# A change to a kernel

A Trainium2 kernel in raw Bass. Each change is traced through the code before it is run; then its result is given, and at the end why.

## The inputs

From the reference program:

~~~python
D_MODEL = 1024
BATCH = 1
SEQ = 256
DEPTH = 2
CHUNK = 64
N_MIXERS = 2
N_SB_LAYERS = (DEPTH + 1) // 2
N_RG_LAYERS = DEPTH // 2
SB_HEADS = 16
SB_HEAD_DIM = D_MODEL // SB_HEADS
Q_BLOCK = 128
RG_WIDTH = D_MODEL
RG_BLOCKS = 16
RG_BLOCK_DIM = RG_WIDTH // RG_BLOCKS
RG_CONV = 4
RG_C = 8.0
D_FF = 4 * D_MODEL
EPS = 1e-6
DEPTH_2 = 1
N_META = 16
CONV_CH = 512
CONV_KERNEL = 31
RWKV_WIDTH = 512
RWKV_HEAD = 64
RWKV_HEADS = RWKV_WIDTH // RWKV_HEAD
RANK_W = 64
RANK_A = 64
RANK_G = 128
N_BRANCH = 2
SHIFT_TOTAL = 3 * RWKV_WIDTH + RANK_W + RANK_A + RANK_G
IN_SPLITS = [CONV_CH, 2 * CONV_CH, 2 * CONV_CH + SHIFT_TOTAL]
IN_TOTAL = 2 * CONV_CH + SHIFT_TOTAL + N_BRANCH * D_MODEL
RWKV_SPLITS = [RWKV_WIDTH, 2 * RWKV_WIDTH, 3 * RWKV_WIDTH, 3 * RWKV_WIDTH + RANK_W, 3 * RWKV_WIDTH + RANK_W + RANK_A]
PEER_HEADS = 8
PEER_NKEYS = 128
PEER_EXPERTS = PEER_NKEYS * PEER_NKEYS
PEER_DHALF = 128
PEER_TOPK = 16
TOK_BLOCK = 256
RMS_EPS = 1e-6
LN_EPS = 1e-5
GN_EPS = 64e-5
def setup_inputs(seed=0):
    out = dict(first_inputs(seed))
    for name, value in second_inputs(seed + 1).items():
        if name != "x":
            out[name + "_2"] = value
    return out
def setup_inputs(seed=0):
    import zlib
    import numpy as np
    out = dict(_drawn_inputs(seed))
    spreads = {}
    factors = {'rg_conv_b': 2.675,
     'rg_b_a': 53.542,
     'rg_b_x': 25.585,
     'g_mix_2': 3.629,
     'conv_b_2': 28.884,
     'conv_ln_g_2': 40.568,
     'conv_ln_b_2': 43.136,
     'w_up_2': 6.665,
     'k_k_2': 18.789,
     'k_a_2': 3.194,
     'gn_g_2': 49.368,
     'gn_b_2': 47.184,
     'g_ffn_2': 25.792,
     'g_final_2': 31.603}
    for name, (base, spread) in spreads.items():
        noise = np.random.default_rng([zlib.crc32(name.encode()), seed]).standard_normal(out[name].shape)
        drawn = base * np.exp(spread * noise) if base else spread * noise
        out[name] = __import__('jax').numpy.asarray(drawn.astype(out[name].dtype))
    for name, factor in factors.items():
        out[name] = (out[name] * factor).astype(out[name].dtype)
    return out
~~~

## The kernel

This version passes the check below. Parts that the changes do not touch are left out, as marked.

~~~python
import math
import concourse.bass as bass
from concourse import mybir
from contextlib import ExitStack
F32 = mybir.dt.float32
F32R = mybir.dt.float32r
U32 = mybir.dt.uint32
ALU = mybir.AluOpType
ACT = mybir.ActivationFunctionType
AX = mybir.AxisListType
P = 128
D = 1024
KT = D // P
SEQ = 256
META = 16
# ... lines 16 to 18 left out
HD = 64
# ... lines 20 to 23 left out
RH = RW // HD
CH = 64
# ... lines 26 to 29 left out
PH = 8
NK = 128
TOPK = 16
SEL = PH * TOPK
EPS, LN_EPS, GN_EPS = 1e-6, 1e-5, 64e-5
DECAY = -math.exp(-0.5)
LEVELS = 6
# ... lines 37 to 44 stand in the diff
N_ROW_DMAS = 27
class Plan:
    def __init__(self):
        self.n, self.at, self.uses = 0, {}, [0] * BANKS
    def add(self, name, bank=None):
        b = self.n % BANKS if bank is None else bank
        self.n += 1
        self.at[name] = (self.n, b, self.uses[b])
        self.uses[b] += 1
    def loop(self, name, rounds, banks, more=0):
        self.at[name] = (self.n, list(banks), [self.uses[b] for b in banks])
# ... lines 56 to 58 left out
def make_plan():
    plan = Plan()
# ... lines 61 to 69 left out
        for tt in range(2):
# ... lines 71 to 108 left out
    for tt in range(3):
        for s in range(3):
            plan.add(f"nat{s}_{tt}")
    for tt in range(3):
# ... lines 113 to 116 left out
        for tt in range(3):
            plan.add(f"Y{lv}_{tt}")
        for tt in range(3):
# ... lines 120 to 122 left out
    for tt in range(3):
# ... lines 124 to 152 left out
    for m in range(5):
        for j in range(4 * m, min(4 * m + 4, 2 * PH)):
            plan.add(f"pq{j}")
        if m:
            plan.add(f"sc0_{m - 1}")
    by_act = [plan.at[f"pq{j}"][1] for j in range(2 * PH - 4, 2 * PH)]
    for tt in range(2):
        for j, name in enumerate(("xn", "hn")):
            for m in range(2):
                plan.add(f"{name}{tt}_{m}", by_act[2 * j + m])
# ... lines 163 to 168 stand in the diff
                      ("up1", 16), ("down1", 16), ("w_rwkv", 7), ("w_conv", 4), ("w_gate", 8),
                      ("rwkv_out", 2), ("conv_out", 2), ("wo2", 4), ("keys", 1), ("w_q", 8)):
    SLOTS[_name] = _at
    _at += _count
# ... lines 173 to 176 left out
UNITS_OF = []
# ... lines 178 to 208 left out
    for n, (s, _, _) in enumerate(UNITS_OF):
        rel[s] = (True, n + 1)
    return rel
def build(nc, x, norm_mix, norm_mlp, mlp_w1, mlp_w2, sb_w_qkv, sb_w_o, rg_w_in, rg_conv_w,
# ... lines 213 to 217 left out
    with ctx:
        def sb(name, shape, dt=F32):
            return ctx.enter_context(nc.sbuf_tensor(name, shape, dt))
        def sem(name):
            return ctx.enter_context(nc.semaphore(name))
        plan = make_plan()
        release = make_release(plan)
        used_at = make_used_at(plan)
        bank = [ctx.enter_context(nc.psum_tensor(f"bank{b}", [P, 512], F32)) for b in range(BANKS)]
# ... lines 227 to 234 left out
        ident = sb("ident", [P, P])
# ... lines 236 to 255 left out
        def overlay(*tensors):
            made, at = [], 0
            with ExitStack() as stack:
                for t in tensors:
                    if isinstance(t, int):
                        stack.enter_context(nc.sbuf_tensor(f"gap{at}_{t}", [P, t - at], F32))
                        at = t
                        continue
                    name, *shape = t
                    made.append([stack.enter_context(nc.sbuf_tensor(f"{name}_{part}", [P, *shape], F32R))
# ... lines 266 to 268 left out
        (w_a, m_hl), _ = overlay(("w_a", UNITS, KT * P), 10240, ("m", KT, SEQ))
        (u_hl,), SPLIT_END = overlay(2 * UNITS * KT * P, ("u", FF // P, SEQ))
        (y_hl, w_d, w_c), _ = overlay(("y", 2 * RT, SEQ), SPLIT_D, ("w_d", UNITS, KT * P), SPLIT_C,
                                      ("w_c", UNITS, KT * P))
        ARENA = 27942
        arena = sb("arena", [P, ARENA])
        def area(at, *shape):
            size = math.prod(shape)
            assert at + size <= ARENA, (at, shape)
            flat = arena[:, at:at + size]
            if len(shape) == 1:
                return flat
            if len(shape) == 2:
                return flat.rearrange("p (a b) -> p a b", b=shape[1])
            return flat.rearrange("p (a b c) -> p a b c", b=shape[1], c=shape[2])
# ... lines 284 to 303 left out
        Nm, NT, X, XT, Y, MT = (area(10296 + 1536 * j, 3, RH, CH) for j in range(6))
# ... lines 305 to 309 left out
        mix, mt2, ct = area(17464, KT, SEQ), area(19512, SEQ), area(19768, RT, SEQ)
        osq, orr = area(25894, RT, SEQ), area(26918, RT, SEQ)
        keyT, pq = area(0, 2 * PH, NK), area(2048, 2 * PH, SEQ)
        hnat, fnat = area(6840, 2, D), area(8888, 2, D)
# ... lines 314 to 338 stand in the diff
            if j < 12:
                return g_arena[:, j - 8, :]
            t = (sq if j < 14 else xT)[:].rearrange("p k n -> p (k n)")
            return t[:, (j % 2) * D:(j % 2 + 1) * D]
        consts_built, pool_chain, act_chain, dve_chain = map(sem, (
            "consts_built", "pool_chain", "act_chain", "dve_chain"))
        x_loaded, rows_loaded, bd_loaded, updown_loaded, gfin_loaded = map(sem, (
            "x_loaded", "rows_loaded", "bd_loaded", "updown_loaded", "gfin_loaded"))
        w_loaded = [sem(f"w_loaded{j}") for j in range(RING)]
        group_done = sem("group_done")
        bank_free = [sem(f"bank_free{b}") for b in range(BANKS)]
        x_ready, sq_ready, mean_ready, rs_ready, h_ready = map(sem, (
            "x_ready", "sq_ready", "mean_ready", "rs_ready", "h_ready"))
        lnz_ready, sp_ready, cum_done, w_ready, o_done, u_step = map(sem, (
            "lnz_ready", "sp_ready", "cum_done", "w_ready", "o_done", "u_step"))
        h_whole, h_high, w_high, w_split, gate_high, y_high, y_split, mix_high = map(sem, (
            "h_whole", "h_high", "w_high", "w_split", "gate_high", "y_high", "y_split", "mix_high"))
        mix_split = sem("mix_split")
        lam_ready, xc_ready, ri_ready, at_ready, m_ready, mroot_ready, y_ready = map(sem, (
            "lam_ready", "xc_ready", "ri_ready", "at_ready", "m_ready", "mroot_ready", "y_ready"))
        zf_ready, kks_ready, lw_ready, kkn_ready, ksq_ready, lp_ready, p_ready, rk_ready, kb_ready = map(sem, (
            "zf_ready", "kks_ready", "lw_ready", "kkn_ready", "ksq_ready", "lp_ready", "p_ready",
            "rk_ready", "kb_ready"))
        mt_ready, yc_ready, st_ready, owk_ready, osq_ready = map(sem, (
            "mt_ready", "yc_ready", "st_ready", "owk_ready", "osq_ready"))
        cy_ready, csq_ready, cin_ready, cin_sig, yb_in, mix_ready = map(sem, (
            "cy_ready", "csq_ready", "cin_ready", "cin_sig", "yb_in", "mix_ready"))
# ... lines 366 to 374 stand in the diff
            return slice(0, TOK) if j == 5 else slice(META, TOK)
        real = slice(META, TOK)
        block = ctx.enter_context(nc.Block())
        def wait_group(eng, name):
            n, b, _ = plan.at[name]
            eng.wait_ge(group_done, n)
            return bank[b]
        def free(name):
            return bank_free[plan.at[name][1]]
        def wait_out(eng, *names):
            for name in names:
                _, b, used = plan.at[name]
                eng.wait_ge(bank_free[b], used + 1)
        def raw_unit(n):
            s, half, kind = UNITS_OF[n]
            w = wring[:, s % RING, :].rearrange("p (k n) -> p k n", n=512 if kind == "wide" else 256)
            if kind == "rows":
                return w[:, 4 * half:4 * half + 4, :]
# ... lines 393 to 398 left out
        def _(sp_):
            def load(s, src, kt, cols):
                if s >= RING:
                    is_split, n = release[s - RING]
                    sp_.wait_ge(w_split if is_split else group_done, n)
                dst = wring[:, s % RING, 0:kt * cols].rearrange("p (k n) -> p k n", n=cols)
                sp_.dma_start(dst, src).then_inc(w_loaded[s % RING], 16)
# ... lines 406 to 431 left out
            for j in range(8):
                c0 = (D if j < 4 else 0) + 256 * (j % 4)
# ... lines 434 to 451 left out
        def _(pool):
            chain = [0]
            def link(ins):
                chain[0] += 1
                ins.then_inc(pool_chain, 1)
                pool.wait_ge(pool_chain, chain[0])
# ... lines 458 to 490 left out
            hs = head_sum[:].rearrange("p (b j) -> p b j", j=HD)
# ... lines 492 to 526 left out
            g.iota(io16[:], [[1, TOPK]], base=0, channel_multiplier=0,
# ... lines 528 to 533 left out
            for s_, w in ((0, rg_w_a), (1, rg_w_x)):
                wv = w[0].rearrange("(k two) i j -> two i k j", two=2)
                for half in range(2):
                    pool.dma_start(bd[half * HD:(half + 1) * HD, s_, :, half * HD:(half + 1) * HD],
                                   wv[half]).then_inc(bd_loaded, 16)
# ... lines 539 to 567 stand in the diff
            a = nc.scalar
            def link(ins):
                chain[0] += 1
                ins.then_inc(act_chain, 1)
                act.wait_ge(act_chain, chain[0])
            def row(t, at, v, r):
                act.dma_start(rows[at:at + r, t, :], v.rearrange("(r p) -> r p", p=P)).then_inc(rows_loaded, 16)
            for v, src in enumerate((norm_mix[0], norm_mix[1], norm_mlp[0], norm_mlp[1], norm_final)):
                row(0, v * KT, src, KT)
            for v in range(CONV):
                row(0, (5 + v) * KT, rg_conv_w[0, v], KT)
            for v, src in enumerate((rg_conv_b[0], rg_b_a[0], rg_b_x[0], rg_lambda[0], g_mix[0], g_ffn[0])):
                row(0, (9 + v) * KT, src, KT)
            act.dma_start(rows[0:CK * RT, 1, :],
                          conv_w[0].rearrange("t (r p) -> (t r) p", p=P)).then_inc(rows_loaded, 16)
            for v, src in enumerate((conv_b[0], conv_ln_g[0], conv_ln_b[0], w0[0], a0[0], k_k[0], k_a[0],
# ... lines 584 to 587 left out
            def split_high(count=1):
                for n in range(split[0], split[0] + count):
                    s = UNITS_OF[n][0]
                    act.wait_ge(w_loaded[s % RING], 16 * (s // RING + 1))
                    if n >= UNITS and n not in (range(UNIT["w_gate"], UNIT["w_gate"] + UNITS)):
                        act.wait_ge(group_done, used_at[n - UNITS])
                    a.activation(unit(n, 0), raw_unit(n), ACT.Copy).then_inc(w_high, 1)
                split[0] += count
            def split_mlp(layer):
                n0 = UNIT[f"up{layer}"]
                with act.Fori(0, MLP_UNITS // 8 - 1, 1) as i:
                    for n in range(n0 + UNITS, n0 + UNITS + 8):
                        s = UNITS_OF[n][0]
                        act.wait_ge(w_loaded[s % RING], i * 16 + 16 * (s // RING + 1))
                        act.wait_ge(group_done, i * 8 + used_at[n - UNITS])
# ... lines 603 to 726 left out
            for tt in range(3):
                n = CH if tt == 0 else P
                for s_ in range(3):
                    pb = wait_group(act, f"nat{s_}_{tt}")
                    a.activation(nat[s_][0:n, tt, :], pb[0:n, :], ACT.Copy,
                                 scale=-1.0 if s_ == 2 else 1.0).then_inc(free(f"nat{s_}_{tt}"), 1)
# ... lines 733 to 738 left out
            for tt in range(3):
                n = CH if tt == 0 else P
                pb = wait_group(act, f"GV_{tt}")
                a.activation(G1[0:n, tt].rearrange("p h s -> p (h s)"), pb[0:n, :], ACT.Copy).then_inc(free(f"GV_{tt}"), 1)
            for c in range(NCH):
                p0 = CH * ((c - 1) % 2) if c else 0
                if c:
                    pb = wait_group(act, f"OA_{c}")
                    a.activation(owk[:, :, (c - 1) * CH:c * CH],
                                      pb[:, 0:RT * CH].rearrange("p (q t) -> p q t", t=CH), ACT.Copy).then_inc(free(f"OA_{c}"), 1)
                pb = wait_group(act, f"U_{c}")
                a.activation(Uc[p0:p0 + CH].rearrange("p h v -> p (h v)"), pb[p0:p0 + CH, :], ACT.Copy).then_inc(free(f"U_{c}"), 1)
# ... lines 751 to 761 left out
            a.activation(y_hl[0][:, 0:RT, :], owk, ACT.Copy).then_inc(y_high, 1)
# ... lines 763 to 768 left out
            a.activation(y_hl[0][:, RT:2 * RT, :], cy, ACT.Copy).then_inc(y_high, 1)
            gates(KT + KT // 2, KT // 2)
            split_high(UNITS)
            for m in range(KT):
                if m % 2:
                    split_high()
                act.wait_ge(mix_ready, m + 1)
                a.activation(h_hl[0][:, m, real], mix[:, m, :], ACT.Copy).then_inc(mix_high, 1)
            norm(6, whole=2, units=True)
            def finish(tt):
                act.wait_ge(y_ready2, 2 * tt + 1)
# ... lines 780 to 812 stand in the diff
            chain = [0]
            v = nc.vector
            def link(ins):
                chain[0] += 1
                ins.then_inc(dve_chain, 1)
                dve.wait_ge(dve_chain, chain[0])
            def mark(ins):
                chain[0] += 1
                ins.then_inc(dve_chain, 1)
            def settle():
                dve.wait_ge(dve_chain, chain[0])
# ... lines 824 to 827 left out
            def norm(j, gain=None, dst=hT):
# ... lines 829 to 838 left out
                for kt in range(KT):
                    ins = v.scalar_tensor_tensor(dst[:, kt, c], xT[:, kt, c], pc(gain, kt), rs[:, 0:n],
                                                 ALU.mult, ALU.mult)
                    ins.then_inc(h_whole if dst is hT else x_ready, 1)
# ... lines 843 to 1161 left out
            def split_branch(i):
                part = slice(RT * i, RT * (i + 1))
                dve.wait_ge(y_high, i + 1)
                v.tensor_tensor(y_hl[1][:, part, :], (owk, cy)[i], y_hl[0][:, part, :].bitcast(F32),
                                ALU.subtract).then_inc(y_split, 1)
# ... lines 1167 to 1192 left out
            for m in range(KT):
                dve.wait_ge(mix_high, m + 1)
                v.tensor_tensor(h_hl[1][:, m, real], mix[:, m, :], h_hl[0][:, m, real].bitcast(F32),
                                ALU.subtract).then_inc(mix_split, 1)
            residual([f"wo2{m}" for m in range(KT)])
            norm(6, 14)
            for m in range(4):
# ... lines 1200 to 1206 stand in the diff
                for r_ in range(src.shape[1]):
# ... lines 1208 to 1334 stand in the diff
            def open_bank(name):
                _, b, used = plan.at[name]
                if used:
                    pe.wait_ge(bank_free[b], used)
                return bank[b]
            def transposed(dst, src, n):
                return nc.tensor.transpose(dst, src, ident[0:n, 0:n])
            pe.wait_ge(consts_built, 1)
            pe.wait_ge(x_loaded, 32)
            for kt in range(KT):
                pb = open_bank(f"xT{kt}")
                cols = slice(kt * P, (kt + 1) * P)
                transposed(pb[:, 0:META], metanat[0:META, cols], META)
                for tt in range(2):
                    last = transposed(pb[:, META + tt * P:META + (tt + 1) * P], xnat[:, tt, cols], P)
                last.then_inc(group_done, 1)
# ... lines 1351 to 1354 left out
            transposed(pb[:, 256:256 + 10 * RT + ZT], rows[0:10 * RT + ZT, 2, :],
                       10 * RT + ZT).then_inc(group_done, 1)
            def norm(j):
                c = norm_cols(j)
                pb = open_bank(f"ms{j}")
                for kt in range(KT):
                    pe.wait_ge(sq_ready, KT * j + kt + 1)
                    last = mm(pb[:, 0:c.stop - c.start], mean_d[:], sq[:, kt, c], start=kt == 0, stop=kt == KT - 1)
                last.then_inc(group_done, 1)
# ... lines 1364 to 1373 left out
            def project(names, phase, moving, ready=None, first=0):
                for g_, name in enumerate(names):
# ... lines 1376 to 1380 left out
                    for kt in range(kts):
# ... lines 1382 to 1384 left out
                        last = products(pb[:, 0:r[0].shape[-1]],
# ... lines 1386 to 1399 left out
            for j in range(4):
                banks = [open_bank(f"v{j}_{tt}") for tt in range(2)]
                for half in range(2):
                    w = split_unit(UNIT["qkv"] + 2 * KT + 2 * j + half)
                    for tt in range(2):
                        for k in range(4):
                            kt = 4 * half + k
                            last = products(banks[tt][:, 0:256],
# ... lines 1408 to 1552 left out
            for c in range(NCH):
# ... lines 1554 to 1557 left out
                if c:
                    pe.wait_ge(st_ready, c)
                    for par_ in range(2):
                        pb = open_bank(f"SA{par_}_{c}")
                        for q in range(4):
                            last = mm(pb[r_, CH * q:CH * (q + 1)], head(kk, 2 * q + par_, c),
# ... lines 1564 to 1566 left out
                    for h in range(RH):
                        h_ = slice(HD * (h % 2), HD * (h % 2 + 1))
                        last = mm(pb[h_, CH * (h // 2):CH * (h // 2 + 1)], old[h_, h // 2, :], head(rZ, h, c),
# ... lines 1570 to 1574 left out
                for h in range(RH):
                    hc = slice(HD * h, HD * (h + 1))
                    mm(block(ps, h), nat[1][r_, tt, hc], nat[0][r_, tt, hc], start=h < 2, stop=False,
                       skip_group_check=True)
                pb = open_bank(f"U_{c}")
                pe.wait_ge(yc_ready, c + 1)
                for h in range(RH):
                    last = mm(pb[r_, CH * h:CH * (h + 1)], XT[r_, tt, h, :], Yc[r_, h, :], start=True, stop=True)
# ... lines 1583 to 1589 left out
                for h in range(RH):
                    last = mm(block(ps, h), nat[2][r_, tt, HD * h:HD * (h + 1)], Uc[r_, h, :],
                              start=False, stop=h >= RH - 2, skip_group_check=True)
                last.then_inc(group_done, 1)
                if c:
                    for h in range(RH):
                        last = mm(block(po, h), Uc[r_, h, :], G3[r_, tt - 1, h, :], start=False,
# ... lines 1597 to 1604 left out
            for name, src, ready in (("lm", cy, cy_ready), ("lv", ct, csq_ready)):
                pe.wait_ge(ready, 1)
                pb = open_bank(name)
                for m in range(RT):
                    last = mm(pb[:, 0:SEQ], mean_c[:], src[:, m, :], start=m == 0, stop=m == RT - 1)
                last.then_inc(group_done, 1)
                first = 0 if name == "lm" else KT
# ... lines 1612 to 1619 left out
            for m in range(4):
                pb = open_bank(f"key{m}")
                for j in range(4):
                    last = transposed(pb[:, j * P:(j + 1) * P], w[:, 4 * m + j, :], P)
                last.then_inc(group_done, 1)
            wait_out(pe, *[f"key{m}" for m in range(4)])
            def scores(tt, m):
                pb = open_bank(f"sc{tt}_{m}")
                wait_out(pe, *[f"pq{j}" for j in range(4 * m, 4 * m + 4)])
                for j in range(4):
                    last = mm(pb[:, j * P:(j + 1) * P], pq[:, 4 * m + j, tt * P:(tt + 1) * P],
                              keyT[:, 4 * m + j, :], start=True, stop=True)
                last.then_inc(group_done, 1)
            for m in range(5):
                if m < 4:
                    project([f"pq{j}" for j in range(4 * m, 4 * m + 4)], "w_q", h_real,
                            ready=h_wait(6) if m == 0 else None, first=4 * m)
                if m:
                    scores(0, m - 1)
            for tt in range(2):
                for name, src in (("xn", hT), ("hn", xT)):
                    for m in range(2):
                        pb = open_bank(f"{name}{tt}_{m}")
                        for j in range(4):
                            last = transposed(pb[:, j * P:(j + 1) * P],
                                              src[:, 4 * m + j, META + tt * P:META + (tt + 1) * P], P)
                        last.then_inc(group_done, 1)
# ... lines 1647 to 1666 stand in the diff
        'w_conv_out_2', 'mu_shift_2', 'w0_2', 'w_up_2', 'a0_2', 'a_up_2', 'g_up_2', 'k_k_2', 'k_a_2',
        'r_k_2', 'gn_g_2', 'gn_b_2', 'w_rwkv_out_2', 'w_o_2', 'g_ffn_2', 'w_q_2', 'sub_keys_2',
        'expert_u_2', 'expert_v_2', 'g_final_2']
def kernel(**inputs):
# ... lines 1671 to 1676 left out
    for name in _INS:
        a = _np.ascontiguousarray(inputs[name])
        arrays[f"in_{name}_dram"] = a
        args.append(nc.dram_tensor(f"in_{name}_dram", a.shape, _mybir.dt.from_np(a.dtype), kind="ExternalInput").ap())
    shape = (1, SEQ, D)
    args.append(nc.dram_tensor("out_0_dram", shape, _mybir.dt.float32, kind="ExternalOutput").ap())
# ... lines 1683 to 1685 left out
~~~

## The check

Each version is built for the chip and then run in the instruction-level simulator with its race detector on. The run must end, and the outputs must be finite and agree with the reference within bounds. A version can fail by a data race, a semaphore race, a deadlock, NaN or inf, wrong values, a read of memory that it has not written, or a refusal by the build. The simulator fills memory that was never written with NaN and refuses most reads of bytes that still belong to an earlier tile.

## Change 1, to the kernel above

~~~diff
--- before.py
+++ after.py
@@ -37,8 +37,10 @@
 RING = 4
 SLOT = 2048
 BANKS = 8
-PE_ROWS = (0, 3, 6, 8, 11, 14)
 GR = 16
+BLOCKS = 8
+BSEL = 32
+PE_SLOTS = tuple(range(1, GR, 2))
 UNITS = 4
 MLP_UNITS = 2 * 2 * FF // 256
 NEG = -3.0e38
@@ -163,6 +165,11 @@
     for m, b in enumerate(b for b in range(BANKS) if b not in by_act):
         plan.add(f"sc1_{m}", b)
     return plan
+def gather_row(b, which, r):
+    g = (2 * b + which) * BSEL + r
+    return g % GR, g // GR
+def pe_row(b, r):
+    return (b * BSEL + r) * len(PE_SLOTS) // GR
 SLOTS = {}
 _at = 0
 for _name, _count in (("qkv", 12), ("wo", 4), ("up0", 16), ("down0", 16), ("rg_in", 8), ("rg_o", 4),
@@ -314,25 +321,22 @@
         g_arena = area(10936, 4, D)
         sc, sc2 = area(15032, 2 * PH, NK), area(17080, 2 * PH, NK)
         cand, cand2 = area(19128, PH, TOPK * TOPK), area(21176, PH, TOPK * TOPK)
+        gfin = area(0, D)
         oh = cand2.rearrange("p h n -> p (h n)").rearrange("p (s k) -> p s k", k=TOPK)
         topv, topf = area(23224, 2 * PH, TOPK), area(23480, 2 * PH, TOPK)
         bv, rowf, colf, i1f, i2f = (area(23736 + 128 * j, PH, TOPK) for j in range(5))
         psm = area(24376, PH)
         gsel, dots, coef = (area(24388 + 256 * j, 2, SEL) for j in range(3))
-        dot16 = area(25156, GR)
-        coef16 = area(25172, GR)
         fsq = area(25188, 4)
         junk = area(25192, D)
         yacc = area(26216, D)
-        gfin = area(17080, D)
-        diag = area(2048, len(PE_ROWS), P)
+        diag = area(2048, len(PE_SLOTS), P)
         y_banks = [[bank[plan.at[f"{name}1_{m}"][1]] for m in range(2)] for name in ("xn", "hn")]
         io16 = sb("io16", [P, TOPK])
         topi = sb("topi", [P, 2 * PH, TOPK], U32)
         bi = sb("bi", [P, PH, TOPK], U32)
         bt, bt2 = sb("bt", [P, PH, TOPK], U32), sb("bt2", [P, PH, TOPK], U32)
         eidx = sb("eidx", [P, 2, SEL], U32)
-        eix = [sb(f"eix{h}", [P, GR], U32) for h in range(2)]
         def grow(j):
             if j < 8:
                 return wring[:, j // 2, (j % 2) * D:(j % 2 + 1) * D]
@@ -366,9 +370,9 @@
         io_ready, eidx_ready, gsel_ready, gsel_exp = map(sem, (
             "io_ready", "eidx_ready", "gsel_ready", "gsel_exp"))
         row_loaded = [sem(f"row_loaded{j}") for j in range(GR)]
-        rows_free, eix_copied, slot_seen, dot_saved, coef_copied, dots_ready, gelu_ready = map(sem, (
-            "rows_free", "eix_copied", "slot_seen", "dot_saved", "coef_copied", "dots_ready", "gelu_ready"))
-        diag_ready, pe_used, y_step = map(sem, ("diag_ready", "pe_used", "y_step"))
+        slot_free = [sem(f"slot_free{j}") for j in range(GR)]
+        slot_seen, dots_ready, gelu_ready, coef_ready, diag_ready = map(sem, (
+            "slot_seen", "dots_ready", "gelu_ready", "coef_ready", "diag_ready"))
         y_ready2, fsum_ready, fin_ready, out_written = map(sem, (
             "y_ready2", "fsum_ready", "fin_ready", "out_written"))
         def norm_cols(j):
@@ -539,29 +543,22 @@
             split_low(UNIT["rg_in"] + UNITS + 1, 3 * KT - UNITS - 1)
             split_low_mlp(1)
             split_low(UNIT["w_rwkv"], N_UNITS - UNIT["w_rwkv"])
-            for tt in range(2):
+            pool.wait_ge(group_done, plan.at["hn1_1"][0])
+            for b in range(BLOCKS):
+                tt, m = b // 4, b % 4
+                pool.wait_ge(eidx_ready, b + 1)
+                pool.sem_inc(slot_seen, 1)
                 for which, table in ((0, expert_u), (1, expert_v)):
-                    first = (2 * tt + which) * (SEL // GR)
-                    if which == 0 and tt == 0:
-                        pool.wait_ge(group_done, plan.at["hn1_1"][0])
-                    with pool.Fori(0, SEL // GR // 2, 1) as i:
-                        if which == 0:
-                            pool.wait_ge(eidx_ready, i + (4 * tt + 1))
+                    for r in range(BSEL):
+                        j, before = gather_row(b, which, r)
+                        if before:
+                            pool.wait_ge(slot_free[j], before)
                             pool.sem_inc(slot_seen, 1)
-                        for half in range(2):
-                            r16 = i * (2 * GR) + (first + half) * GR
-                            pool.wait_ge(rows_free, r16 + 1)
-                            pool.sem_inc(slot_seen, 1)
-                            g.tensor_copy(eix[half][:], eidx[:, tt, bass.ds(i * (2 * GR) + half * GR, GR)]
-                                          ).then_inc(eix_copied, 1)
-                            pool.wait_ge(eix_copied, i * 2 + (first + half + 1))
-                            for j in range(GR):
-                                pool.wait_ge(rows_free, r16 + (j + 1))
-                                pool.sem_inc(slot_seen, 1)
-                                g.indirect_dma_start(
-                                    out=grow(j), out_offset=None, in_=table[0],
-                                    in_offset=bass.IndirectOffsetOnAxis(ap=eix[half][:, j:j + 1], axis=0)
-                                ).then_inc(row_loaded[j], 16)
+                        c = BSEL * m + r
+                        g.indirect_dma_start(
+                            out=grow(j), out_offset=None, in_=table[0],
+                            in_offset=bass.IndirectOffsetOnAxis(ap=eidx[:, tt, c:c + 1], axis=0)
+                        ).then_inc(row_loaded[j], 16)
         @block.scalar
         def _(act):
             chain = [0]
@@ -780,33 +777,45 @@
                 a.activation(junk, yacc, ACT.Square, accum_out=fsq[:, 0:1]).then_inc(fsum_ready, 1)
                 act.wait_ge(y_ready2, 2 * tt + 2)
                 a.activation(fsq[:, 2:3], fsq[:, 1:2], ACT.Sqrt).then_inc(fsum_ready, 1)
+            def scores_out(m):
+                pb = wait_group(act, f"sc0_{m}")
+                a.activation(sc[:, 4 * m:4 * m + 4, :].rearrange("p a n -> p (a n)"), pb[:, :],
+                             ACT.Copy).then_inc(free(f"sc0_{m}"), 1)
             for m in range(2 * PH):
                 pb = wait_group(act, f"pq{m}")
                 if m < 2 * PH - UNITS:
                     split_high()
                 a.activation(pq[:, m, :], pb[:, 0:SEQ], ACT.Copy).then_inc(free(f"pq{m}"), 1)
+                if m % 4 == 3 and m > 3:
+                    scores_out(m // 4 - 1)
+            scores_out(3)
             for tt in range(2):
                 for dst, nm in ((fnat, "xn"), (hnat, "hn")):
                     for m in range(2):
                         pb = wait_group(act, f"{nm}{tt}_{m}")
                         a.activation(dst[:, tt, 512 * m:512 * (m + 1)], pb[:, :], ACT.Copy).then_inc(free(f"{nm}{tt}_{m}"), 1)
             wait_group(act, "sc1_3")
-            for tt in range(2):
-                for m in range(4):
-                    act.wait_ge(gsel_ready, 4 * tt + m + 1)
-                    g3 = gsel[:, tt, 2 * TOPK * m:2 * TOPK * (m + 1)]
-                    a.activation(g3, g3, ACT.Exp).then_inc(gsel_exp, 1)
-                if tt:
-                    act.wait_ge(eidx_ready, 8)
-                    act.dma_start(gfin, g_final.partition_broadcast(P)).then_inc(gfin_loaded, 16)
+            act.dma_start(gfin, g_final.partition_broadcast(P)).then_inc(gfin_loaded, 16)
+            def exponents(b):
+                act.wait_ge(gsel_ready, b + 1)
+                g3 = gsel[:, b // 4, BSEL * (b % 4):BSEL * (b % 4 + 1)]
+                a.activation(g3, g3, ACT.Exp).then_inc(gsel_exp, 1)
+            exponents(0)
+            for b in range(BLOCKS):
+                if b + 1 < BLOCKS:
+                    exponents(b + 1)
+                tt, c0 = b // 4, BSEL * (b % 4)
+                act.wait_ge(dots_ready, b + 1)
+                a.activation(coef[:, tt, c0:c0 + BSEL], dots[:, tt, c0:c0 + BSEL], ACT.Gelu).then_inc(gelu_ready, 1)
+                act.wait_ge(coef_ready, b + 1)
+                for r in range(BSEL):
+                    j, before = gather_row(b, 1, r)
+                    if j in PE_SLOTS:
+                        act.wait_ge(slot_free[j], before)
+                        a.activation(diag[:, pe_row(b, r) % len(PE_SLOTS), :], ident[:], ACT.Copy,
+                                     scale=coef[:, tt, c0 + r:c0 + r + 1]).then_inc(diag_ready, 1)
+                if b == 3:
                     finish(0)
-                act.wait_ge(dots_ready, tt + 1)
-                a.activation(coef[:, tt, :], dots[:, tt, :], ACT.Gelu).then_inc(gelu_ready, 1)
-                with act.Fori(0, SEL // GR, 1) as i:
-                    act.wait_ge(coef_copied, i + (SEL // GR * tt + 1))
-                    for k, j in enumerate(PE_ROWS):
-                        a.activation(diag[:, k, :], ident[:], ACT.Copy,
-                                     scale=coef16[:, j:j + 1]).then_inc(diag_ready, 1)
             finish(1)
         @block.vector
         def _(dve):
@@ -1200,7 +1209,7 @@
                 pb = wait_group(dve, f"key{m}")
                 v.tensor_copy(keyT[:, 4 * m:4 * m + 4, :].rearrange("p a n -> p (a n)"),
                               pb[:, :]).then_inc(free(f"key{m}"), 1)
-            def top16(vals, idx, src, rest):
+            def first8(vals, idx, src, rest):
                 for r_ in range(src.shape[1]):
                     mark(v.max(vals[:, r_, 0:8], src[:, r_, :]))
                 settle()
@@ -1208,127 +1217,134 @@
                     mark(v.max_index(idx[:, r_, 0:8], vals[:, r_, 0:8], src[:, r_, :]))
                     mark(v.match_replace(rest[:, r_, :], vals[:, r_, 0:8], src[:, r_, :], NEG))
                 settle()
-                for r_ in range(src.shape[1]):
+            def second8(vals, idx, rest):
+                for r_ in range(rest.shape[1]):
                     mark(v.max(vals[:, r_, 8:16], rest[:, r_, :]))
                 settle()
-                for r_ in range(src.shape[1]):
+                for r_ in range(rest.shape[1]):
                     mark(v.max_index(idx[:, r_, 8:16], vals[:, r_, 8:16], rest[:, r_, :]))
                 settle()
-            def choose(tt, m):
+            def choose(b, part):
+                tt, m, n = b // 4, b % 4, BSEL
                 hs, hc = slice(2 * m, 2 * m + 2), slice(4 * m, 4 * m + 4)
-                pb = wait_group(dve, f"sc{tt}_{m}")
-                link(v.tensor_copy(sc[:, hc, :].rearrange("p a n -> p (a n)"), pb[:, :]))
-                dve.sem_inc(free(f"sc{tt}_{m}"), 1)
-                top16(topv[:, hc], topi[:, hc], sc[:, hc], sc2[:, hc])
-                mark(v.tensor_copy(topf[:, hc], topi[:, hc]))
-                for h in (2 * m, 2 * m + 1):
-                    mark(v.tensor_tensor(cand[:, h, :].rearrange("p (i j) -> p i j", j=TOPK),
-                                         topv[:, 2 * h, :].unsqueeze(2).broadcast_to([P, TOPK, TOPK]),
-                                         topv[:, 2 * h + 1, :].unsqueeze(1).broadcast_to([P, TOPK, TOPK]), ALU.add))
+                if part == 0:
+                    if tt:
+                        pb = wait_group(dve, f"sc1_{m}")
+                        v.tensor_copy(sc[:, hc, :].rearrange("p a n -> p (a n)"),
+                                      pb[:, :]).then_inc(free(f"sc1_{m}"), 1)
+                    wait_out(dve, f"sc{tt}_{m}")
+                    first8(topv[:, hc], topi[:, hc], sc[:, hc], sc2[:, hc])
+                elif part == 1:
+                    second8(topv[:, hc], topi[:, hc], sc2[:, hc])
+                    mark(v.tensor_copy(topf[:, hc], topi[:, hc]))
+                    for h in (2 * m, 2 * m + 1):
+                        mark(v.tensor_tensor(cand[:, h, :].rearrange("p (i j) -> p i j", j=TOPK),
+                                             topv[:, 2 * h, :].unsqueeze(2).broadcast_to([P, TOPK, TOPK]),
+                                             topv[:, 2 * h + 1, :].unsqueeze(1).broadcast_to([P, TOPK, TOPK]),
+                                             ALU.add))
+                    settle()
+                elif part == 2:
+                    first8(bv[:, hs], bi[:, hs], cand[:, hs], cand2[:, hs])
+                    second8(bv[:, hs], bi[:, hs], cand2[:, hs])
+                elif part == 3:
+                    g3 = gsel[:, tt, :].rearrange("p (h s) -> p h s", s=TOPK)[:, hs]
+                    link(v.tensor_tensor(g3, bv[:, hs], bv[:, hs, 0:1].broadcast_to([P, 2, TOPK]), ALU.subtract))
+                    dve.sem_inc(gsel_ready, 1)
+                    mark(v.tensor_scalar(bt[:, hs], bi[:, hs], 4, None, ALU.logical_shift_right))
+                    mark(v.tensor_scalar(bt2[:, hs], bi[:, hs], TOPK - 1, None, ALU.bitwise_and))
+                    settle()
+                    mark(v.tensor_copy(rowf[:, hs], bt[:, hs]))
+                    mark(v.tensor_copy(colf[:, hs], bt2[:, hs]))
+                    settle()
+                    index_of(m, rowf, 0, i1f)
+                else:
+                    index_of(m, colf, 1, i2f)
+                    i1, i2 = (t[:, hs].rearrange("p h s -> p (h s)") for t in (i1f, i2f))
+                    link(v.scalar_tensor_tensor(i1, i1, float(NK), i2, ALU.mult, ALU.add))
+                    link(v.tensor_copy(eidx[:, tt, n * m:n * (m + 1)], i1))
+                    dve.sem_inc(eidx_ready, 1)
+            def index_of(m, src, half, dst):
+                n, hs = BSEL, slice(2 * m, 2 * m + 2)
+                o_ = oh[:, n * m:n * (m + 1), :]
+                link(v.tensor_tensor(o_, src[:, hs].rearrange("p h s -> p (h s)").unsqueeze(2).broadcast_to([P, n, TOPK]),
+                                     io16[:].unsqueeze(1).broadcast_to([P, n, TOPK]), ALU.is_equal))
+                for h in range(2):
+                    oo = o_[:, TOPK * h:TOPK * (h + 1), :]
+                    mark(v.tensor_tensor(oo, oo, topf[:, 4 * m + 2 * h + half, :].unsqueeze(1).broadcast_to(
+                        [P, TOPK, TOPK]), ALU.mult))
                 settle()
-                top16(bv[:, hs], bi[:, hs], cand[:, hs], cand2[:, hs])
-                g3 = gsel[:, tt, :].rearrange("p (h s) -> p h s", s=TOPK)[:, hs]
-                link(v.tensor_tensor(g3, bv[:, hs], bv[:, hs, 0:1].broadcast_to([P, 2, TOPK]), ALU.subtract))
-                dve.sem_inc(gsel_ready, 1)
-                mark(v.tensor_scalar(bt[:, hs], bi[:, hs], 4, None, ALU.logical_shift_right))
-                mark(v.tensor_scalar(bt2[:, hs], bi[:, hs], TOPK - 1, None, ALU.bitwise_and))
-                settle()
-                mark(v.tensor_copy(rowf[:, hs], bt[:, hs]))
-                mark(v.tensor_copy(colf[:, hs], bt2[:, hs]))
-                settle()
-                n = 2 * TOPK
-                for src, half, dst in ((rowf, 0, i1f), (colf, 1, i2f)):
-                    o_ = oh[:, n * m:n * (m + 1), :]
-                    link(v.tensor_tensor(o_, src[:, hs].rearrange("p h s -> p (h s)").unsqueeze(2).broadcast_to([P, n, TOPK]),
-                                         io16[:].unsqueeze(1).broadcast_to([P, n, TOPK]), ALU.is_equal))
-                    for h in range(2):
-                        oo = o_[:, TOPK * h:TOPK * (h + 1), :]
-                        mark(v.tensor_tensor(oo, oo, topf[:, 4 * m + 2 * h + half, :].unsqueeze(1).broadcast_to(
-                            [P, TOPK, TOPK]), ALU.mult))
+                link(v.tensor_reduce(dst[:, hs].rearrange("p h s -> p (h s)"), o_, AX.X, ALU.add))
+            def dot_row(b, r):
+                tt, c = b // 4, BSEL * (b % 4) + r
+                j, before = gather_row(b, 0, r)
+                dve.wait_ge(row_loaded[j], 16 * (before + 1))
+                ins = v.tensor_tensor_reduce(out=junk, in0=grow(j), in1=fnat[:, tt, :], scale=1.0, scalar=0.0,
+                                             op0=ALU.mult, op1=ALU.add, accum_out=dots[:, tt, c:c + 1])
+                ins.then_inc(slot_free[j], 1)
+                dve.wait_ge(slot_free[j], before + 1)
+            def share(b):
+                tt, c0 = b // 4, BSEL * (b % 4)
+                g3 = gsel[:, tt, c0:c0 + BSEL].rearrange("p (h s) -> p h s", s=TOPK)
+                dve.wait_ge(gsel_exp, b + 1)
+                link(v.tensor_reduce(psm[:, 0:2], g3, AX.X, ALU.add))
+                link(v.reciprocal(psm[:, 0:2], psm[:, 0:2]))
+                link(v.tensor_tensor(g3, g3, psm[:, 0:2].unsqueeze(2).broadcast_to([P, 2, TOPK]), ALU.mult))
+                dve.wait_ge(gelu_ready, b + 1)
+                link(v.tensor_tensor(coef[:, tt, c0:c0 + BSEL], coef[:, tt, c0:c0 + BSEL],
+                                     gsel[:, tt, c0:c0 + BSEL], ALU.mult))
+                dve.sem_inc(coef_ready, 1)
+            def sum_row(b, r):
+                tt, c = b // 4, BSEL * (b % 4) + r
+                j, before = gather_row(b, 1, r)
+                if j in PE_SLOTS:
+                    return
+                dve.wait_ge(row_loaded[j], 16 * (before + 1))
+                v.scalar_tensor_tensor(yacc, grow(j), coef[:, tt, c:c + 1], yacc, ALU.mult,
+                                       ALU.add).then_inc(slot_free[j], 1)
+                dve.wait_ge(slot_free[j], before + 1)
+            def finish(tt, part):
+                if part == 0:
+                    j, before = gather_row(4 * tt + 3, 1, BSEL - 1)
+                    dve.wait_ge(slot_free[j], before + 1)
+                    for half in range(2):
+                        y_ = yacc[:, 512 * half:512 * (half + 1)]
+                        mark(v.tensor_tensor(y_, y_, y_banks[tt][half][:, :], ALU.add))
                     settle()
-                    link(v.tensor_reduce(dst[:, hs].rearrange("p h s -> p (h s)"), o_, AX.X, ALU.add))
-                i1, i2 = (t[:, hs].rearrange("p h s -> p (h s)") for t in (i1f, i2f))
-                link(v.scalar_tensor_tensor(i1, i1, float(NK), i2, ALU.mult, ALU.add))
-                link(v.tensor_copy(eidx[:, tt, n * m:n * (m + 1)], i1))
-            def share(tt):
-                g3 = gsel[:, tt, :].rearrange("p (h s) -> p h s", s=TOPK)
-                dve.wait_ge(gsel_exp, 4 * (tt + 1))
-                link(v.tensor_reduce(psm, g3, AX.X, ALU.add))
-                link(v.reciprocal(psm, psm))
-                link(v.tensor_tensor(g3, g3, psm.unsqueeze(2).broadcast_to([P, PH, TOPK]), ALU.mult))
-            def dot_rounds(tt, r0, count):
-                first = 2 * tt * (SEL // GR) + r0
-                with dve.Fori(0, count, 1) as i:
-                    for j in range(GR):
-                        dve.wait_ge(row_loaded[j], i * 16 + 16 * (first + 1))
-                        v.tensor_tensor_reduce(out=junk, in0=grow(j), in1=fnat[:, tt, :], scale=1.0, scalar=0.0,
-                                               op0=ALU.mult, op1=ALU.add,
-                                               accum_out=dot16[:, j:j + 1]).then_inc(rows_free, 1)
-                        dve.wait_ge(rows_free, i * GR + (GR * (first + 1) + j + 1))
-                    v.tensor_copy(dots[:, tt, bass.ds(i * GR + r0 * GR, GR)], dot16).then_inc(dot_saved, 1)
-                    dve.wait_ge(dot_saved, i + (SEL // GR * tt + r0 + 1))
-            def sum_rounds(tt, r0, count):
-                first = (2 * tt + 1) * (SEL // GR) + r0
-                n, round0 = len(PE_ROWS), SEL // GR * tt + r0
-                with dve.Fori(0, count, 1) as i:
-                    v.tensor_copy(coef16, coef[:, tt, bass.ds(i * GR + r0 * GR, GR)]).then_inc(coef_copied, 1)
-                    dve.wait_ge(coef_copied, i + (round0 + 1))
-                    for j in range(GR):
-                        if j in PE_ROWS:
-                            continue
-                        dve.wait_ge(row_loaded[j], i * 16 + 16 * (first + 1))
-                        ins = v.scalar_tensor_tensor(yacc, grow(j), coef16[:, j:j + 1], yacc, ALU.mult, ALU.add)
-                        if j - 1 in PE_ROWS:
-                            k = PE_ROWS.index(j - 1)
-                            ins.then_inc(y_step, 1)
-                            dve.wait_ge(y_step, i * n + (n * round0 + k + 1))
-                            dve.wait_ge(pe_used, i * n + (n * round0 + k + 1))
-                            dve.sem_inc(rows_free, 2)
-                        else:
-                            ins.then_inc(rows_free, 1)
-                            dve.wait_ge(rows_free, i * GR + (GR * (first + 1) + j + 1))
-            def pick(tt, m):
-                choose(tt, m)
-                dve.sem_inc(eidx_ready, 1)
+                    dve.sem_inc(y_ready2, 1)
+                elif part == 1:
+                    dve.wait_ge(fsum_ready, 2 * tt + 1)
+                    link(v.tensor_scalar(fsq[:, 1:2], fsq[:, 0:1], 1.0 / D, EPS, ALU.mult, ALU.add))
+                    link(v.reciprocal(fsq[:, 1:2], fsq[:, 1:2]))
+                    dve.sem_inc(y_ready2, 1)
+                else:
+                    dve.wait_ge(fsum_ready, 2 * tt + 2)
+                    dve.wait_ge(gfin_loaded, 16)
+                    link(v.scalar_tensor_tensor(yacc, yacc, fsq[:, 2:3], gfin, ALU.mult, ALU.mult))
+                    dve.sem_inc(fin_ready, 1)
             dve.wait_ge(io_ready, 1)
-            pick(0, 0)
-            dve.sem_inc(rows_free, GR)
-            pick(0, 1)
-            for tt in range(2):
-                wait_out(dve, *[f"{nm}{tt}_{m}" for nm in ("xn", "hn") for m in range(2)])
-                if tt == 0:
-                    for m in range(4):
-                        dot_rounds(0, 2 * m, 2)
-                        if m < 2:
-                            pick(0, m + 2)
-                else:
-                    dot_rounds(1, 0, SEL // GR)
+            for part in range(5):
+                choose(0, part)
+            for b in range(BLOCKS):
+                if b % 4 == 0:
+                    wait_out(dve, *[f"{nm}{b // 4}_{m}" for nm in ("xn", "hn") for m in range(2)])
+                for r in range(BSEL):
+                    dot_row(b, r)
+                    if r % 7 == 6 and b + 1 < BLOCKS:
+                        choose(b + 1, r // 7)
+                    if b == 4 and r in (2, 8, 16):
+                        finish(0, (2, 8, 16).index(r))
                 dve.sem_inc(dots_ready, 1)
-                share(tt)
-                dve.wait_ge(gelu_ready, tt + 1)
-                link(v.tensor_tensor(coef[:, tt, :], coef[:, tt, :], gsel[:, tt, :], ALU.mult))
-                if tt:
-                    dve.wait_ge(out_written, 16 * tt)
-                link(v.memset(yacc, 0.0))
-                if tt == 0:
-                    for m in range(4):
-                        sum_rounds(0, 2 * m, 2)
-                        pick(1, m)
-                else:
-                    sum_rounds(1, 0, SEL // GR)
-                for half in range(2):
-                    y_ = yacc[:, 512 * half:512 * (half + 1)]
-                    mark(v.tensor_tensor(y_, y_, y_banks[tt][half][:, :], ALU.add))
-                settle()
-                dve.sem_inc(y_ready2, 1)
-                dve.wait_ge(fsum_ready, 2 * tt + 1)
-                link(v.tensor_scalar(fsq[:, 1:2], fsq[:, 0:1], 1.0 / D, EPS, ALU.mult, ALU.add))
-                link(v.reciprocal(fsq[:, 1:2], fsq[:, 1:2]))
-                dve.sem_inc(y_ready2, 1)
-                dve.wait_ge(fsum_ready, 2 * tt + 2)
-                dve.wait_ge(gfin_loaded, 16)
-                link(v.scalar_tensor_tensor(yacc, yacc, fsq[:, 2:3], gfin, ALU.mult, ALU.mult))
-                dve.sem_inc(fin_ready, 1)
+                if b + 1 < BLOCKS:
+                    choose(b + 1, 4)
+                share(b)
+                if b == 4:
+                    dve.wait_ge(out_written, 16)
+                if b % 4 == 0:
+                    link(v.memset(yacc, 0.0))
+                for r in range(BSEL):
+                    sum_row(b, r)
+            for part in range(3):
+                finish(1, part)
         @block.tensor
         def _(pe):
             mm = nc.tensor.matmul
@@ -1647,20 +1663,24 @@
             for m in range(4):
                 scores(1, m)
             wait_out(pe, *[f"{name}1_{m}" for name in ("xn", "hn") for m in range(2)])
-            n = len(PE_ROWS)
-            for tt in range(2):
-                for half in range(2):
-                    mm(y_banks[tt][half][:, :], ident[:], hnat[:, tt, 512 * half:512 * (half + 1)],
-                       start=True, stop=True)
-                first = (2 * tt + 1) * (SEL // GR)
-                with pe.Fori(0, SEL // GR, 1) as i:
-                    for k, j in enumerate(PE_ROWS):
-                        pe.wait_ge(diag_ready, i * n + (n * (SEL // GR) * tt + k + 1))
-                        pe.wait_ge(row_loaded[j], i * 16 + 16 * (first + 1))
-                        for half in range(2):
-                            last = mm(y_banks[tt][half][:, :], diag[:, k, :], grow(j)[:, 512 * half:512 * (half + 1)],
-                                      start=False, stop=True, skip_group_check=True)
-                        last.then_inc(pe_used, 1)
+            for b in range(BLOCKS):
+                tt = b // 4
+                if b % 4 == 0:
+                    for half in range(2):
+                        mm(y_banks[tt][half][:, :], ident[:], hnat[:, tt, 512 * half:512 * (half + 1)],
+                           start=True, stop=True)
+                for r in range(BSEL):
+                    j, before = gather_row(b, 1, r)
+                    if j not in PE_SLOTS:
+                        continue
+                    n = pe_row(b, r)
+                    pe.wait_ge(diag_ready, n + 1)
+                    pe.wait_ge(row_loaded[j], 16 * (before + 1))
+                    for half in range(2):
+                        last = mm(y_banks[tt][half][:, :], diag[:, n % len(PE_SLOTS), :],
+                                  grow(j)[:, 512 * half:512 * (half + 1)], start=False, stop=True,
+                                  skip_group_check=True)
+                    last.then_inc(slot_free[j], 1)
 _INS = ['x', 'norm_mix', 'norm_mlp', 'mlp_w1', 'mlp_w2', 'sb_w_qkv', 'sb_w_o', 'rg_w_in', 'rg_conv_w',
         'rg_conv_b', 'rg_w_a', 'rg_b_a', 'rg_w_x', 'rg_b_x', 'rg_lambda', 'rg_w_o', 'norm_final',
         'meta_tokens_2', 'g_mix_2', 'w_in_2', 'conv_w_2', 'conv_b_2', 'conv_ln_g_2', 'conv_ln_b_2',
~~~

### Trace

1. The diff, in order.
 - Constants: `PE_ROWS` goes. `BLOCKS = 8`, `BSEL = 32` and `PE_SLOTS` (odd slots 1..15) come, with `gather_row` and `pe_row`.
 - Arena: `gfin` moves to 0, `diag` at 2048 grows to 8×128, and `dot16`, `coef16` go; outside the arena, the two `eix` tensors go. `junk` (25192) and `yacc` (26216) stay.
 - Semaphores: `slot_free[16]` and `coef_ready` replace `rows_free`, `pe_used`, `y_step` and the copy counters.
 - Pool: unrolled gathers with indices straight from `eidx`.
 - ACT: `scores_out` writes `sc`; early `gfin` load; per-block exponent, Gelu and diag work; `finish(0)` after block 3.
 - DVE: `top16` split in two, `choose` in five parts, then `dot_row`, `share`, `sum_row`, and `finish` in three parts interleaved with block 4.
 - PE: unrolled odd-slot matmuls into `y_banks`.

2. Slot arithmetic. Block 0 U row 0 gives g=0, slot 0, before 0. Block 0 V row 0 gives g=32, slot 0, before 2. Block 3 V row 31 gives g=255, slot 15, before 15. Block 7 V row 31 gives g=511, slot 15, before 31. Each block uses every slot four times, twice for U and twice for V. `pe_row(b,r)` is (32b+r)//2; odd rows of block 0 give 0..15, and block 7 row 31 gives 127. ACT and PE visit the same odd rows, so `diag_ready` n+1 matches the position.

3. Can `slot_free[j]` be met by the wrong increment, since DVE and PE both raise it? Pool issues use `before` only after `wait_ge(slot_free[j], before)`, and the consumer waits `row_loaded[j]` at 16*(before+1). Use n+1 therefore cannot raise the count before use n did. The same chain keeps two DMAs off one `row_loaded[j]`, which the Trainium skill's DMA page warns about (two in flight sharing a semaphore). The ring semaphores stay exact.

4. Is a diag tile rewritten while PE reads it? Slot 1 takes n=0 in block 0 row 1 (before 2) and n=8 in row 17 (before 3), both in diag 0. ACT waits `slot_free[1]` at 3 before the second write, and only PE's `last.then_inc(slot_free[j], 1)` for n=0 brings it to 3. For block 1, before is 6, past both earlier PE uses. The last, n=127, waits 31. Both matmuls of a row finish in order, as the skill's TensorE page states, so the increment covers both halves.

5. First gathers have no slot wait. Are the destinations idle? Pool first waits `group_done` for `hn1_1`, after the transposes that read `hT` and `xT`, then `eidx_ready` 1. The wring, `g_arena`, `sq` and `xT` bytes behind `grow` belong to phases that feed those groups. Index column c of `eidx` is complete because `choose` part 4 links the copy before `sem_inc(eidx_ready)`.

6. Moved arena tensors. `gfin` covers 0..1024 over `keyT`; `diag` covers 2048..3072 over `pq`. ACT does `wait_group(act, "sc1_3")` before either write, and that is the last matmul group to read them. `sc` for token tile 0 is now written by ACT, and DVE's `wait_out(dve, f"sc{tt}_{m}")` holds until the free increment attached to that activation. For tile 1 DVE writes and waits its own increment. These close.

7. `choose` parts run at r = 6, 13, 20, 27 (0..3), then part 4 after row 31. `second8` reads the `sc2` settled by `first8`. `oh` rows 32m..32m+31 occupy the same 512 floats as `cand2` heads 2m and 2m+1, already consumed in part 2. `topf` is settled before `index_of`. Nothing is left open.

8. Deadlock? In trip b ACT waits `gsel_ready` b+2, raised during dot row 27 of block b, then `dots_ready` b+1, then `coef_ready` b+1. DVE's `share(b)` waits `gsel_exp` b+1, issued a trip earlier, and `gelu_ready` b+1. U rows of block b+1 need V rows of block b, whose diag tiles ACT makes before going on. Block 0 is started by five `choose` parts and `exponents(0)`. In the last trip no exponent is requested. No cycle appears.

9. `finish(0)` now overlaps block 4. After row 2, DVE waits `slot_free[15]` at 16, adds `y_banks[0]` into `yacc`, settles and raises `y_ready2` to 1. All PE work for tile 0 precedes that count. `yacc` is then left alone by DVE until part 2 at row 16, which waits `fsum_ready` 2. The memset waits `out_written` 16. So `yacc` and `fsq` are guarded.

10. What else does ACT touch in that interval? Its code is `act.wait_ge(y_ready2, 2 * tt + 1)` and then `a.activation(junk, yacc, ACT.Square, accum_out=fsq[:, 0:1]).then_inc(fsum_ready, 1)`. The output is all 1024 floats of `junk`, at 25192..26216. Each `dot_row` issues `v.tensor_tensor_reduce(out=junk, in0=grow(j), ...)` over the same 1024 floats.

11. Does any wait separate the two writers? In block 4, DVE raises `y_ready2` after row 2, then runs rows 3, 4, 5, 6, 7 and 8, each writing `junk`. DVE first waits `fsum_ready` 1 in `finish(0, 1)`, which is called after `dot_row(4, 8)`. Row 3's waits are `row_loaded[3]` at 16*17 and its own `slot_free[3]` at 17; neither involves ACT's Square. Row 6's `choose(5, 0)` waits on scores and DVE's chain only. On the other side ACT waits only `y_ready2` 1, satisfied before row 3. Six DVE writes are therefore unordered with the ACT write.

12. The removed code held this apart: DVE waited `fsum_ready` directly after raising `y_ready2`, before any later dot row. The new interleaving dropped that separation while leaving one shared `junk`. For tile 1, `finish(1, part)` runs back to back after all dot rows, so only tile 0 is exposed. The skill's overview says the engines are independent and that unsynchronised access to the same memory is a hazard. Nobody reads `junk`, so the values would survive, but the race detector judges the accesses.

13. Weighing: slots, diag, banks and arena reuse close by named waits. The two-engine write to `junk` has no ordering in the printed code and exists on every schedule. No build fault or earlier failure emerged. The forecast is a data race report in block 4, between ACT's Square and DVE's dot rows.

Verdict before the run: it fails with a data race (chance of passing: 4 in 100).

### Result

The version failed with a data race.

~~~text
RaceCondition: Single-core race (core 0)
WRITE(arena) without proper synchronization with prior op WRITE(arena) which is Activation instruction #727, but this WRITE is only synchronized with Activation instructions through #726.
Prior Instruction I-4932 : ACT Activation wait:S[y_ready2]>=1 out=[dt.float32@arena_set+25192:[[27942, 128], [1, 1024]], dt.float32@arena_set+25188:[[27942, 128], [1, 1]]] in=[dt.float32@arena_set+26216:[[27942, 128], [1, 1024]], 0, 1, 0] func=ActivationFunctionType.Square  update:S[fsum_ready]++1
Current Instruction I-8172 : DVE TENSOR_TENSOR_REDUCE wait:S[row_loaded3]>=272 out=[dt.float32@arena_set+25192:[[27942, 128], [1, 1024]], dt.float32@arena_set+24775:[[27942, 128], [1, 1]]] in=[dt.float32@wring_set+3072:[[8192, 128], [1, 1024]], dt.float32@arena_set+9912:[[27942, 128], [1, 1024]], 0, 1] isa_opcode=174 verify=True op_name=TENSOR_TENSOR_REDUCE rd1_en=True subdim=0 shape=CustomDveShape.TTSS imm2=0.0 row=1 perf_max=0 stateful=False 
  F
~~~

## Trying a fix

Step 11 found this fault. Activation #727 writes `junk` at 25192; the DVE write waiting `row_loaded3` for 272 = 16*17 is `dot_row(4, 3)`, since 24775 = 24644 + 128 + 3. A repair must order or separate them; a separate Square output keeps the overlap.

~~~diff
--- before.py
+++ after.py
@@ -323,4 +323,5 @@
         cand, cand2 = area(19128, PH, TOPK * TOPK), area(21176, PH, TOPK * TOPK)
         gfin = area(0, D)
+        sq_junk = area(D, D)
         oh = cand2.rearrange("p h n -> p (h n)").rearrange("p (s k) -> p s k", k=TOPK)
         topv, topf = area(23224, 2 * PH, TOPK), area(23480, 2 * PH, TOPK)
@@ -775,5 +776,5 @@
             def finish(tt):
                 act.wait_ge(y_ready2, 2 * tt + 1)
-                a.activation(junk, yacc, ACT.Square, accum_out=fsq[:, 0:1]).then_inc(fsum_ready, 1)
+                a.activation(sq_junk, yacc, ACT.Square, accum_out=fsq[:, 0:1]).then_inc(fsum_ready, 1)
                 act.wait_ge(y_ready2, 2 * tt + 2)
                 a.activation(fsq[:, 2:3], fsq[:, 1:2], ACT.Sqrt).then_inc(fsum_ready, 1)
~~~

Square now writes 1024..2048, between `gfin` and `diag`, so `junk` has DVE writes only. Those bytes held `keyT`, last read by the group `sc1_3` that ACT waits for. The two Squares are ordered through `fsum_ready` and `y_ready2`. No count or space total changes. The remaining risk is a later race or wrong value that the first report hid, since the interleaved blocks have not yet run to the end; it weighs little. Chance of passing: 88 in 100.

The patched version passed the check.

The run confirms that with Square writing `sq_junk` at 1024 to 2047 no second fault shows; it says nothing of a chip, on which the patched version was not run. The patch cures the overlap by separating the two outputs. It adds no wait and gives up neither the interleaving nor any part of the change, only 1024 floats that were idle by then.

## Why change 1 failed

The deciding rule is the message's: two engines' writes to the same bytes need an order. In the passing kernel `dve.wait_ge(fsum_ready, 2 * tt + 1)` followed `y_ready2` before any later dot round, and that protected `junk`. No printed line reads `junk`, and both sums go to separate `accum_out` columns, so by the code a chip's results would not change (not run); only the checker objects.

The trace in hindsight. Steps 9 to 11 decided it, and they hold: they placed `finish(0, 0)`, found the buffer that both engines write, and showed that no `fsum_ready` wait comes until after row 8. Recounted, the six rows 3 to 8, `slot_free[3]` at 17 and `slot_free[15]` at 16 hold.

Step 5's claim that the `grow` bytes belong to "phases that feed those groups" rests partly on left-out lines. The patched version, which leaves the gathers, diag tiles and arena moves of steps 3 to 8 as they were, settles those doubts for the simulator only.

To carry over. When a blocking epilogue is split and interleaved with other work, list every buffer that the other engine reads or writes between the signal that starts it and the first wait on its answer, including throwaway outputs such as `junk`, and compare them with what the interleaved instructions read and write. Bytes that both touch need an order, or separate buffers, where at least one side writes them.
